# A change to a kernel

A Trainium2 kernel in raw Bass. Each change is traced through the code before it is run; then its result is given, and at the end why.

## The inputs

From the reference program:

~~~python
D_MODEL = 2048
BATCH = 1
SEQ = 512
DEPTH = 1
ATT_HEADS = 16
ATT_KV_HEADS = 2
HEAD_DIM = 64
ATT_WIDTH = ATT_HEADS * HEAD_DIM
KV_WIDTH = ATT_KV_HEADS * HEAD_DIM
WINDOW = 128
ATT_BLOCK = 128
ROT_DIM = HEAD_DIM // 4
ROPE_THETA = 500000.0
SSD_HEADS = 16
SSD_HEAD_DIM = 64
SSD_WIDTH = SSD_HEADS * SSD_HEAD_DIM
SSD_GROUPS = 2
SSD_STATE = 128
CONV_WIDTH = 4
SSD_CHUNK = 128
XBC_WIDTH = SSD_WIDTH + 2 * SSD_GROUPS * SSD_STATE
MIX_WIDTH = ATT_WIDTH + SSD_WIDTH
OFF_Q = ATT_WIDTH
OFF_K = OFF_Q + KV_WIDTH
OFF_V = OFF_K + KV_WIDTH
OFF_Z = OFF_V + SSD_WIDTH
OFF_XBC = OFF_Z + XBC_WIDTH
IN_WIDTH = OFF_XBC + SSD_HEADS
N_KEYS = 128
N_EXPERTS = N_KEYS * N_KEYS
PEER_HEADS = 8
PEER_KEY_DIM = 128
PEER_TOPK = 16
PEER_BLOCK = 128
ALPHA = (2.0 * DEPTH) ** 0.25
BETA = (8.0 * DEPTH) ** -0.25
LN_EPS = 1e-5
N_MOD = 6
kernel_name = "hymba_swa_ssd_peer_deepnorm_adaln"
_drawn_inputs = setup_inputs
def setup_inputs(seed: int = 0) -> dict:
    key = jax.random.key(seed)
    ks = jax.random.split(key, 24)
    f32 = jnp.float32
    nrm = lambda k, shape, s: jax.random.normal(k, shape, f32) * s
    half = PEER_KEY_DIM // 2
    dt0 = jnp.exp(jax.random.uniform(ks[7], (DEPTH, SSD_HEADS), f32, math.log(1e-3), math.log(1e-1)))
    dt_bias = dt0 + jnp.log(-jnp.expm1(-dt0))
    return {
        "x": nrm(ks[0], (BATCH, SEQ, D_MODEL), 1.0),
        "c": nrm(ks[1], (BATCH, D_MODEL), 1.0),
        "positions": jnp.broadcast_to(jnp.arange(SEQ, dtype=jnp.int32), (BATCH, SEQ)),
        "w_ada": nrm(ks[2], (DEPTH, D_MODEL, N_MOD * D_MODEL), 0.1 * D_MODEL ** -0.5),
        "b_ada": nrm(ks[3], (DEPTH, N_MOD * D_MODEL), 0.01),
        "w_in": nrm(ks[4], (DEPTH, D_MODEL, IN_WIDTH), D_MODEL ** -0.5),
        "conv_w": nrm(ks[5], (DEPTH, CONV_WIDTH, XBC_WIDTH), CONV_WIDTH ** -0.5),
        "conv_b": nrm(ks[6], (DEPTH, XBC_WIDTH), 0.01),
        "dt_bias": dt_bias,
        "a_log": jnp.log(jax.random.uniform(ks[8], (DEPTH, SSD_HEADS), f32, 1.0, 16.0)),
        "d_skip": 1.0 + nrm(ks[9], (DEPTH, SSD_HEADS), 0.01),
        "ssd_norm_w": 1.0 + nrm(ks[10], (DEPTH, SSD_WIDTH), 0.01),
        "attn_sinks": nrm(ks[11], (DEPTH, ATT_HEADS), 0.5),
        "w_out": nrm(ks[12], (DEPTH, MIX_WIDTH, D_MODEL), BETA * MIX_WIDTH ** -0.5),
        "ln1_g": 1.0 + nrm(ks[13], (DEPTH, D_MODEL), 0.01),
        "ln1_b": nrm(ks[14], (DEPTH, D_MODEL), 0.01),
        "peer_wq": nrm(ks[15], (DEPTH, D_MODEL, PEER_HEADS, PEER_KEY_DIM), D_MODEL ** -0.5),
        "peer_k1": nrm(ks[16], (DEPTH, N_KEYS, half), half ** -0.5),
        "peer_k2": nrm(ks[17], (DEPTH, N_KEYS, half), half ** -0.5),
        "peer_u": nrm(ks[18], (DEPTH, N_EXPERTS, D_MODEL), D_MODEL ** -0.5),
        "peer_v": nrm(ks[19], (DEPTH, N_EXPERTS, D_MODEL), BETA),
        "ln2_g": 1.0 + nrm(ks[20], (DEPTH, D_MODEL), 0.01),
        "ln2_b": nrm(ks[21], (DEPTH, D_MODEL), 0.01),
    }
def setup_inputs(seed=0):
    import zlib
    import numpy as np
    out = dict(_drawn_inputs(seed))
    spreads = {}
    factors = {'conv_b': 2.738,
     'd_skip': 4.076,
     'ssd_norm_w': 3.553,
     'attn_sinks': 7.692,
     'ln2_g': 5.741,
     'ln2_b': 5.526}
    for name, (base, spread) in spreads.items():
        noise = np.random.default_rng([zlib.crc32(name.encode()), seed]).standard_normal(out[name].shape)
        drawn = base * np.exp(spread * noise) if base else spread * noise
        out[name] = __import__('jax').numpy.asarray(drawn.astype(out[name].dtype))
    for name, factor in factors.items():
        out[name] = (out[name] * factor).astype(out[name].dtype)
    return out
~~~

## The kernel

This version passes the check below. Parts that the changes do not touch are left out, as marked.

~~~python
import math
from contextlib import ExitStack
import concourse.bass as bass
from concourse import mybir
P = 128
D = 2048
KT = D // P
S = 512
TB = S // P
HEADS, HD = 16, 64
KV = 2
GH = HEADS // KV
# ... lines 13 to 18 left out
KVW = 2 * KV * HD
SLICES = 8
MODS = 6
WIDTHS = (2, 2, 4, 4, 4)
CHUNKS = len(WIDTHS)
GROUPED = 4
CW = D // GROUPED
ADAS = 8
PH, PK = 8, 16
NKEY = 128
PICKS = PH * PK
# ... lines 30 to 32 left out
DB = TB - 1
DT = DB * P
GT = 4
GROUPS = NKEY // GT
UNIT = 1024
RAWS = 4
SLOTS = 4
TG = 16
# ... lines 41 to 47 stand in the diff
EXP_AT, COLS_AT, SC_AT = (12, 28, 53, 77), (19, 43, 67), (3, 19, 45)
GATES_AT = (34, 58, 82)
BATCHES = 2
GATES_FOR = P // OH // BATCHES
def share(c):
    return max(i for i, (start, _) in enumerate(SHARES) if start <= c)
def picks_to(c):
    ends = [start for start, _ in SHARES[1:]] + [GROUPS]
# ... lines 56 to 64 left out
K = 1024
HT = 0
WIN = 8 * K
WT = 22 * K
SPARE = 26 * K
QZ = 28 * K
GM = 0
# ... lines 72 to 77 left out
PARTS = 26 * K
WP, UP, HP = 2 * 2 * GT * DT, 2 * 2 * UNIT, 2 * KT * DT
LATE = PARTS + WP + UP + HP
ARENA = LATE + 2048
WINB = 3
# ... lines 83 to 93 left out
LATER_ACC = 44 * K
# ... lines 95 to 98 left out
TAIL = (DB, 0, 1, 2)
# ... lines 100 to 102 left out
X_PARTS = ((0, KS[2][0]), (KS[2][0], KT))
# ... lines 104 to 107 left out
LAST = {27: 4, 31: 3, 47: 5, **{n: 4 for n in range(Q0 + KT - 1, OUT, KT)}, **{n: 4 for n in range(OUT + 7, UNITS, 8)}}
# ... lines 109 to 113 left out
    return sum(places for at, places in LAST.items() if at <= n)
# ... lines 115 to 132 left out
G1_ROW, SC2_ROW, SH2_ROW = OUT, 183, 187
assert max(SUMS_AT) < SC2_ROW
class Steps:
    def __init__(self, engine, semaphore, base=0, held=None):
        self.engine, self.semaphore, self.base, self.held, self.n = engine, semaphore, base, held, 0
# ... lines 138 to 144 left out
    wide = ap.unsqueeze(axis)
# ... lines 146 to 148 left out
class Group:
    def __init__(self, kind, c, p=None, at_share=0):
        self.kind, self.c, self.p = kind, c, p
# ... lines 152 to 156 left out
        self.second = p is None and c == 1
    def val(self, times, plus=0):
        at = times * self.c + plus
        return at if self.p is None else self.p * (2 * times) + at
    def unit(self, j):
        if self.kind == "ahead":
            return self.val(2 * GT, j - 2 * GT)
        return self.val(4 * GT, j - 2 * GT * (AHEAD + 1))
    def picks(self):
        return SHARES[share(min(self.c, GROUPS - 1))][1] if self.p is None else self.n
    def sums(self):
        if self.p is not None:
            return self.n
        return SHARES[share(self.c - 1)][1] if self.c else 0
# ... lines 171 to 178 left out
    def slot(self, q):
        n = 2 * picks_to(self.c) if self.p is None else 2 * (self.n * self.c + self.base)
        return (n + q) % SLOTS
    def ring(self, q):
        at = self.slot(q)
# ... lines 184 to 187 left out
        at = times * (self.c // 2) + plus
# ... lines 189 to 195 left out
        if self.kind in ("first", "full"):
# ... lines 197 to 206 left out
def stream(engine, group):
    group(Group("start", 0))
    group(Group("ahead", 1))
    with engine.Fori(1, AHEAD // 2) as p:
        for c in range(2):
            group(Group("ahead", c, p))
    for i in range(1, len(SHARES)):
# ... lines 214 to 222 stand in the diff
                  ln2_g, ln2_b, out):
    with ExitStack() as ctx:
        def sb(name, shape, dt=F32):
            return ctx.enter_context(nc.sbuf_tensor(name, shape, dt))
        def sem(name):
            return ctx.enter_context(nc.semaphore(name))
        taken = {}
        def at(off, *dims, base=None):
            n = math.prod(dims)
            flat = (arena if base is None else base)[:, off:off + n]
            if len(dims) == 1:
                return flat
            names = "abcd"[:len(dims)]
            return flat.rearrange(f"p ({' '.join(names)}) -> p {' '.join(names)}", **dict(zip(names[1:], dims[1:])))
# ... lines 237 to 240 left out
        ident = sb("ident", [P, P])
# ... lines 242 to 249 left out
        mod_cols = sb("mod_cols", [P, MODS * KT])
# ... lines 251 to 261 left out
        turns = sb("turns", [P, 2, TB, NF])
        trig = sb("trig", [P, 2, TB, NF])
        dt_all = sb("dt_all", [P, TB, HEADS])
        da_all = sb("da_all", [P, TB, HEADS])
        dt_abs = sb("dt_abs", [P, TB, HEADS])
# ... lines 267 to 272 stand in the diff
            early("below_win_parts", [P, WPART])
            win_parts = early("win_parts", [P, WINB, 2, 512], F32R)
# ... lines 275 to 288 left out
        with nc.sbuf_tensor("arena", [P, ARENA], F32) as arena:
            pass
        below_parts = sb("below_parts", [P, PARTS])
        w_parts = sb("w_parts", [P, 2, 2, GT, DT], F32R)
        split = sb("split", [P, 2, 2, UNIT], F32R)
        h2_parts = sb("h2_parts", [P, 2, KT, DT], F32R)
# ... lines 295 to 300 stand in the diff
            return ps[:, i, :] if n == 1 else ps[:, i:i + n, :]
        def wide(i, *dims):
            flat = ps[:, :, :].rearrange("p b n -> p (b n)")[:, 512 * i:512 * i + math.prod(dims)]
            names = "abcd"[:len(dims)]
            return flat.rearrange(f"p ({' '.join(names)}) -> p {' '.join(names)}", **dict(zip(names[1:], dims[1:])))
# ... lines 306 to 343 left out
        m_t = at(ACC + K, GH, P)
        wt = at(WT, 4, 1024, base=below_parts)
# ... lines 346 to 351 stand in the diff
        late = LATE
        ids = place("d", late, TB, PICKS).bitcast(U32)
        gates = place("d", late, TB, PICKS)
        key_t = place("d", late, NKEY)
        stats = place("d", late, TB, 4, 6)
        mv = place("d", late, TB, 2)
        spread_of = place("d", late, TB)
        inv_root = place("d", late, TB)
# ... lines 360 to 364 left out
        h2_t = at(HT, KT, S, base=below_parts)
# ... lines 366 to 386 left out
        pre_raw = wt
# ... lines 388 to 390 left out
        raw = at(RAW, RAWS, UNIT, base=below_parts)
        gel = at(GEL, 2, DT, base=below_parts)
        h2_t_dense = h2_t[:, :, 0:DT]
        out4 = at(OUT4, TB, D)
        acc_v = out4[:, DB, :]
# ... lines 396 to 404 stand in the diff
        ada_full = [sem(f"ada_full{i}") for i in range(ADAS)]
        ada_used = sem("ada_used")
        win_full = [sem(f"win_full{i}") for i in range(WINB)]
        win_used = sem("win_used")
        win_high = sem("win_high")
        win_split = sem("win_split")
        h_high = sem("h_high")
        h_split = sem("h_split")
# ... lines 413 to 418 left out
        mod_ready = sem("mod_ready")
        h_ready = sem("h_ready")
        proj_done = sem("proj_done")
        proj_bank_free = sem("proj_bank_free")
        conv_ready = sem("conv_ready")
        silu_done = sem("silu_done")
        dve_own = sem("dve_own")
        act_own = sem("act_own")
        names = (
# ... lines 428 to 452 stand in the diff
        gm_full = [sem(f"gm_full{i}") for i in range(2)]
        block = ctx.enter_context(nc.Block())
        @block.sync
        def _(sp):
            sp.dma_start(c_tmp[:, :], c_cols[:, :]).then_inc(c_loaded, 16)
            for to, what in ((b_cols, b_ada_cols), (convw, conv_w), (convb, conv_b), (normw, norm_w), (pos_i, pos_cols)):
                sp.dma_start(to[:, :], what[:, :]).then_inc(small_loaded, 16)
# ... lines 460 to 469 left out
            for c in range(CHUNKS):
                for m in range(2):
                    for j in range(WIDTHS[c]):
                        ada_chunk_tile(c, m, j)
                    if m == 0 and c < 2:
                        first, end = X_PARTS[c]
                        sp.dma_start(h_cols[:, first:end, :], x_cols[:, first:end, :]).then_inc(x_loaded[c], 16)
            def later_load(n):
                m, k, tile = LATER[n // KT], n % KT, 2 * KT + n
                if n < 2 * KT:
                    sp.wait_ge(ada_used, tile - 3)
                    to, full = ada[:, n % 4, :], ada_full[n % 4]
                else:
                    if n >= 2 * KT + 2:
                        sp.wait_ge(ada_used, tile - 1)
                    to, full = later_ada[:, tile % 2, :], ada_full[tile % 2]
                sp.dma_start(to, w_ada[k * P:(k + 1) * P, m * D:(m + 1) * D]).then_inc(full, 16)
# ... lines 487 to 489 left out
            sp.dma_start(x1, x_rows.rearrange("(b p) d -> p b d", p=P)).then_inc(x1_loaded, 16)
            sp.dma_start(key_t, keys[:, :]).then_inc(key_loaded, 16)
# ... lines 492 to 506 stand in the diff
                    weights(slot, w_q[bass.ds(i * 4 + slot, 1), :, :].rearrange("a p n -> (a p) n"))
            sp.wait_ge(x1_ready, TB)
            sp.dma_start(x1_out[:, :, :], x1).then_inc(x1_moved, 16)
# ... lines 510 to 513 left out
            sp.wait_ge(q_ps, PH)
            v_tiles = v_tab.rearrange("(a b) d -> b a d", b=NKEY)
# ... lines 516 to 522 stand in the diff
                if n == GATES_AT[DB - 1] + 6:
                    sp.wait_ge(topk_done, TB)
                    for j in range(RAWS):
                        sp.dma_start(raw[:, j, :], v_tiles[j, :, 0:UNIT]).then_inc(raw_full[j], 16)
            for i in range(max(EARLY - 6 - GATES_AT[DB - 1], 0), GATES_FOR):
# ... lines 528 to 534 stand in the diff
                    sp.wait_ge(w_ready, g.val(GT, i - 1))
# ... lines 536 to 541 stand in the diff
                    buf = g.c % 2
                    sp.dma_start(gm[:, buf, :, :], gates_out[:, :, bass.ds(g.val(GT), GT), :].rearrange("p a b c -> p a (b c)"))\
                        .then_inc(gm_full[buf], 16)
                if g.kind == "start":
                    for i in range(GT):
                        read_back(g, i)
                for j, (table, i, half) in enumerate(g.units):
                    if g.kind == "ahead" and j % 2 == 0:
                        read_back(g, j // 2)
                    slot = j % RAWS
                    if g.second and j < RAWS:
                        continue
                    sp.wait_ge(unit_split, g.unit(j - RAWS + 1))
                    if table == "u":
                        what = u_units[bass.ds(g.val(2 * GT, 2 * i + half), 1), :, :]
                    else:
                        what = v_tiles[bass.ds(g.val(GT, i - GT), 1), :, half * UNIT:(half + 1) * UNIT]
# ... lines 559 to 567 stand in the diff
            sp.wait_ge(out_done, 16 * TB)
        @block.gpsimd
        def _(pool):
            def load(p):
                n, raw, full = 2 * p, win_raw[p % WINB], win_full[p % WINB]
# ... lines 573 to 608 left out
            for n in range(EARLY):
                pool.wait_ge(pre_high, n + 1)
                part = pre_parts[n % PRE_SPLITS]
# ... lines 612 to 617 left out
            def gathered(table, row, pick, slot):
# ... lines 619 to 626 left out
                ).then_inc(ring_full[slot], 16)
            def picked(sets, rows, picks, n):
                for c in range(sets):
                    for t, table in enumerate((u_tab, v_tab)):
                        for q in range(n):
                            at_row = 2 * n * c + t * n + q
# ... lines 633 to 638 stand in the diff
        def _(act):
            own = Steps(act, act_own)
            act.wait_ge(c_loaded, 16)
            nc.scalar.activation(c_act[:, :], c_tmp[:, :], ACT.Exp, scale=-1.0).then_inc(c_exp, 1)
# ... lines 643 to 664 left out
            def evict(n):
                for m in range(LAST[n]):
                    act.wait_ge(proj_done, placed(n - 1) + m + 1)
                    if n < LEFT:
                        tile = 4 * FIRST_UNITS[n][0] + m
                        to, what = x_raw[:, tile, :], ps[:, tile, :]
                    elif n < Q0:
                        to, what = (kvdt[:, m, :], ps[:, m, 0:KVW + HEADS]) if m < 4 else (x_raw[:, 7, :], ps[:, 4, :])
                    elif n < XB:
                        cols = (n - Q0) // KT * 512
                        to, what = q_rows[:, m, cols:cols + 512], ps[:, m, :]
                    elif n < Z0:
                        to, what = xb_raw[:, m, :], ps[:, m, :]
                    else:
                        cols = (n - Z0) // KT * 512
                        to, what = z_rows[:, m, cols:cols + 512], ps[:, m, :]
# ... lines 681 to 696 left out
            def segments_out(i):
                b, g = i // 2, i % 2
                act.wait_ge(m_ready, 2 * i)
                for c in range(2):
                    act.wait_ge(seg_ps, 2 * i + c + 1)
                    for h in range(4):
                        head = g * GH + 4 * c + h
                        ins = nc.scalar.activation(decay[:, c, h, :], ps[:, 4 + c, h * P:(h + 1) * P], ACT.Relu, scale=-1.0,
                                                   bias=acum[:, b, head:head + 1])
# ... lines 706 to 725 left out
            def beside(n):
# ... lines 727 to 735 left out
                if n in (64, 65):
                    half = n - 64
                    act.wait_ge(conv_ready, half + 1)
                    part = x_conv[:, 4 * half:4 * half + 4, :]
# ... lines 740 to 760 left out
                if n == SSD:
# ... lines 762 to 764 left out
                    nc.scalar.activation(z_rows[:, :, 0:512], z_rows[:, :, 0:512], ACT.Silu).then_inc(z_silu, 1)
                    act.wait_ge(cum_ready, 1)
# ... lines 767 to 772 stand in the diff
                if G1_ROW <= n < G1_ROW + 4:
                    row_out(g1b, n - G1_ROW, n - G1_ROW)
                if SC2_ROW <= n < SC2_ROW + 4:
                    row_out(sc2b, n - SC2_ROW, 4 + n - SC2_ROW)
# ... lines 777 to 815 left out
            def spread_root(m, n):
                act.wait_ge(var_ready, n + 1)
                own(nc.scalar.activation(inv_root[:, m:m + 1], spread_of[:, m:m + 1], ACT.Ln))
                nc.scalar.activation(inv_root[:, m:m + 1], inv_root[:, m:m + 1], ACT.Exp, scale=-0.5).then_inc(root_ready, 1)
            for m in range(TB):
# ... lines 821 to 829 stand in the diff
                nc.scalar.activation(q8[:, h, :], bank(h), ACT.Copy).then_inc(q8_ready, 1)
            act.wait_ge(h2_split, 1)
            act.wait_ge(x1_moved, 16)
            def scores(m):
                act.wait_ge(sc_ps, m + 1)
                if m:
# ... lines 836 to 842 stand in the diff
            def early_gelu(t):
                b = t % 2
                act.wait_ge(pre_used, 2 * t + 2)
                if t >= 2:
                    act.wait_ge(acts_stored[b], 16 * (t // 2))
                nc.scalar.activation(pre_gel[:, b, :], ps[:, 6 + b, 0:DT], ACT.Gelu).then_inc(pre_gelu, 1)
                act.wait_ge(pre_gelu, t + 1)
                act.dma_start(acts_out[t, :, :], pre_gel[:, b, :]).then_inc(acts_stored[b], 16)
# ... lines 851 to 861 left out
            for n in range(EARLY):
# ... lines 863 to 870 left out
                for m in range(DB):
                    if n == SC_AT[m]:
                        scores(m + 1)
                    if n == COLS_AT[m] + 1:
                        act.wait_ge(cols_ps, m + 1)
                        nc.scalar.activation(pick_cols[:, :, m * P:(m + 1) * P], ps[:, 4, 0:3 * P].rearrange("p (a b) -> p a b", a=3), ACT.Copy)\
# ... lines 877 to 879 left out
            def group(g):
                buf = g.c % 2
                for j in g.steps():
                    if g.units:
                        act.wait_ge(raw_full[j % RAWS], g.unit(0) * 4 + (16 * (j // RAWS + 1)))
# ... lines 885 to 897 stand in the diff
                            act.wait_ge(w_ready, g.val(GT, i - 1))
                            nc.scalar.activation(gel[:, i % 2, :], ps[:, 6 + i % 2, 0:DT], ACT.Gelu).then_inc(tile_gelu, 1)
                        if due == "high":
# ... lines 901 to 908 stand in the diff
            dve.wait_ge(c_exp, 1)
# ... lines 910 to 915 left out
            nc.vector.tensor_tensor(firsts[:, :], firsts[:, :], ident[:, 96:97], ALU.add).then_inc(firsts_set, 1)
# ... lines 917 to 928 left out
            two_pi, part = 2 * math.pi, 6.28125
# ... lines 930 to 937 left out
            for m in (1, 4):
                part = b_cols[:, m * KT:(m + 2) * KT]
# ... lines 940 to 1087 left out
            def spread(m):
                own(nc.vector.bn_aggr(mv[:, m, :], stats[:, m, :, :].rearrange("p a b -> p (a b)")))
                nc.vector.tensor_scalar(spread_of[:, m:m + 1], mv[:, m, 1:2], EPS, None, ALU.add).then_inc(var_ready, 1)
            def beside(n):
# ... lines 1092 to 1180 left out
                    if n == SEG + 3 * i + 2:
                        summed(i)
# ... lines 1183 to 1189 stand in the diff
                    own(nc.vector.tensor_tensor(sc2b, ln1gb, sc2b, ALU.mult))
                if n == SC2_ROW + 6:
                    own(nc.vector.tensor_scalar(ln1gb, ln1gb, ALPHA, None, ALU.mult))
                if n == SC2_ROW + 7:
                    own(nc.vector.tensor_scalar(ln1bb, ln1bb, ALPHA, None, ALU.mult))
# ... lines 1195 to 1215 left out
            def half_stats(m, row, n):
                for j in range(2 * n, 2 * n + 2):
                    ins = nc.vector.bn_stats(stats[:, m, j, :], row[:, j * 512:(j + 1) * 512])
                return ins
            def one_over_spread(m, n):
                y, v, t = inv_root[:, m:m + 1], spread_of[:, m:m + 1], root_part[:, m:m + 1]
                dve.wait_ge(root_ready, n + 1)
                own(nc.vector.scalar_tensor_tensor(t, y, v, y, ALU.mult, ALU.mult))
                own(nc.vector.tensor_scalar(t, t, -0.5, 1.5, ALU.mult, ALU.add))
                own(nc.vector.tensor_tensor(y, y, t, ALU.mult))
# ... lines 1226 to 1236 stand in the diff
                for values, _, source, _ in rows:
                    ins = nc.vector.max(values[:, 0:8], source)
# ... lines 1239 to 1325 left out
            def dot(g, q):
                slot = g.slot(q)
# ... lines 1328 to 1333 left out
            def weigh(g):
                n = g.sums()
                dve.wait_ge(gelu_done, g.val(1))
                dve.wait_ge(row_used, g.row(SLOTS - n))
                nc.vector.tensor_tensor(w4[:, 0:n], act4[:, 0:n], gates[:, DB, bass.ds(g.pick(-n), n)], ALU.mult).then_inc(picks_w, 1)
                dve.wait_ge(picks_w, g.val(1))
            def add_row(g, q):
                n = g.sums()
                slot = g.slot(q - n)
                dve.wait_ge(ring_full[slot], g.ring(q - n))
                dve.wait_ge(row_used, g.row(q - n + SLOTS))
# ... lines 1345 to 1359 stand in the diff
                    if g.units:
                        dve.wait_ge(high_done, g.unit(j + 1))
                        nc.vector.tensor_tensor(split[:, j % 2, 1, :], raw[:, j % RAWS, :], split[:, j % 2, 0, :].bitcast(F32), ALU.subtract)\
                            .then_inc(unit_split, 1)
                    for i, due in g.tiles_at(j):
                        if due == "made":
                            if g.kind in ("first", "full"):
                                dve.wait_ge(tile_gelu, g.val(GT, i + 1 + 2 - AHEAD * GT))
# ... lines 1368 to 1387 left out
                    sums, dots = PICK_STEPS["second" if g.second else g.kind, g.sums(), g.picks()]
# ... lines 1389 to 1392 left out
                    for q, step_at in enumerate(sums):
                        if step_at == j:
                            add_row(g, q)
# ... lines 1396 to 1427 stand in the diff
                w = WIDTHS[c]
                for j in range(w):
                    n = first_tile[c] + m * w + j
                    pe.wait_ge(ada_full[n % ADAS], 16 * (n // ADAS + 1))
                    if j == 0 and c and m == 0:
                        pe.wait_ge(mod_ready, c)
                    if j == 0 and m:
                        pe.wait_ge(ada_row, 2 * c + 1)
# ... lines 1436 to 1447 left out
            def later_part(n):
                i, k, tile = n // KT, n % KT, 2 * KT + n
                if n < 2 * KT:
                    what, full, count = ada[:, n % 4, :], ada_full[n % 4], 16 * (2 * KT // ADAS + n // 4 + 1)
                else:
                    what, full, count = later_ada[:, tile % 2, :], ada_full[tile % 2], 16 * (2 * KT // ADAS + 2 * KT // 4 + (n - 2 * KT) // 2 + 1)
# ... lines 1454 to 1462 left out
            def later_sums(i):
                from_acc = acc if i < 2 else later_acc
                pe.wait_ge(ada_row, 2 * CHUNKS + i + 1)
                for k in range(KT):
                    a, part = k // GROUPED, slice(k % GROUPED * P, (k % GROUPED + 1) * P)
# ... lines 1468 to 1470 left out
            def unit_at(n):
                k = k_of(n)
                first, last = (n - OUT) % 8 == 0 if n >= OUT else k == 0, n in LAST
# ... lines 1474 to 1509 left out
            def turn(dst, src):
                return nc.tensor.transpose(dst, src, ident[:, :])
# ... lines 1512 to 1590 left out
            def beside(n):
# ... lines 1592 to 1658 left out
                for b in range(TB):
                    done = SEG + 6 * b + 5
                    if n in (done + 4, done + 5):
# ... lines 1662 to 1667 stand in the diff
                if SH2_ROW <= n < SH2_ROW + 4:
                    row_part(3, n - SH2_ROW, 8 + n - SH2_ROW)
            pe.wait_ge(consts, 18)
            pe.wait_ge(firsts_set, 1)
# ... lines 1672 to 1686 left out
                beside(n)
            for m in range(TB):
# ... lines 1689 to 1700 stand in the diff
                        ins.then_inc(q_ps, 1)
                if k < KT - 1:
                    ins.then_inc(wt_used, 1)
            pe.wait_ge(key_loaded, 16)
            pe.wait_ge(q8_ready, PH)
            def scores(m):
                if m:
                    pe.wait_ge(sc_ready, m)
# ... lines 1709 to 1714 left out
            def unit(parts, b, half):
                high, low = parts[:, 0, :], parts[:, 1, :]
                for kk in range(8):
                    k = half * 8 + kk
                    cols = slice(kk * P, (kk + 1) * P)
                    for n, (lhs, rhs) in enumerate(((high, 0), (high, 1), (low, 0))):
                        ins = nc.tensor.matmul(ps[:, 6 + b, 0:DT], lhs[:, cols], h2_parts[:, rhs, k, :],
                                               start=k == 0 and n == 0, stop=k == KT - 1 and n == 2)
                return ins
# ... lines 1724 to 1744 left out
            for n in range(EARLY):
# ... lines 1746 to 1748 left out
                unit(pre_parts[n % PRE_SPLITS], n // 2 % 2, n % 2).then_inc(pre_used, 1)
                for m in range(DB):
                    if n == COLS_AT[m]:
                        turned(m)
                    if m + 2 < TB and n == SC_AT[m] + 1:
                        scores(m + 2)
# ... lines 1755 to 1777 stand in the diff
                        ins = unit(split[:, j % 2, :, :], i % 2, half)
                    else:
                        high, low = split[:, j % 2, 0, :], split[:, j % 2, 1, :]
                        pe.wait_ge(w_ready, g.val(GT, i + 1 - GT))
                        for m in range(DB):
                            if i == 0 and not (g.second and (half == 0 or m == 0)):
                                pe.wait_ge(v_read, g.val(2 * DB, (half - 2) * DB + m - DB + (0 if g.kind == "ahead" else 1)))
                            for n, (lhs, rhs) in enumerate(((0, high), (0, low), (1, high))):
                                for b in range(2):
                                    ins = nc.tensor.matmul(ps[:, g.bank_of(half, m) + b, :], w_parts[:, buf, lhs, i, m * P:(m + 1) * P], rhs[:, b * 512:(b + 1) * 512],
                                                           start=i == 0 and n == 0, stop=i == GT - 1 and n == 2)
                    ins.then_inc(unit_used, 1)
# ... lines 1790 to 1844 left out
~~~

## The check

Each version is built for the chip and then run in the instruction-level simulator with its race detector on. The run must end, and the outputs must be finite and agree with the reference within bounds. A version can fail by a data race, a semaphore race, a deadlock, NaN or inf, wrong values, a read of memory that it has not written, or a refusal by the build. The simulator fills memory that was never written with NaN and refuses most reads of bytes that still belong to an earlier tile.

## Change 1, to the kernel above

~~~diff
--- before.py
+++ after.py
@@ -41,7 +41,7 @@
 OH = 8
 HOTS = 4
 AHEAD = 12
-SHARES = ((0, 2), (AHEAD, 5), (28, 6))
+SHARES = ((0, 2), (AHEAD, 5), (16, 6), (30, 0))
 MOST = max(n for _, n in SHARES)
 EARLY = 2 * GT * AHEAD
 PRE_RAWS, PRE_SPLITS = 4, 3
@@ -214,9 +214,10 @@
         start, end = SHARES[i][0], SHARES[i + 1][0] if i + 1 < len(SHARES) else GROUPS
         group(Group("first" if i == 1 else "full", start))
         group(Group("full", start + 1))
-        with engine.Fori(start // 2 + 1, end // 2) as p:
-            for c in range(2):
-                group(Group("full", c, p, i))
+        if end > start + 2:
+            with engine.Fori(start // 2 + 1, end // 2) as p:
+                for c in range(2):
+                    group(Group("full", c, p, i))
     group(Group("last", GROUPS))
 def decoder_layer(nc, x_rows, x_cols, c_cols, pos_cols, w_ada, b_ada_cols, w_slices, conv_w, conv_b,
                   dt_bias, a_log, d_skip, norm_w, sinks, w_out, ln1_g, ln1_b, w_q, keys, u_units, u_tab, v_tab,
@@ -267,6 +268,8 @@
         var = sb("var", [P, KV])
         root = sb("root", [P, KV])
         root_t = sb("root_t", [P, KV])
+        h2_gain = sb("h2_gain", [P, KT])
+        h2_shift = sb("h2_shift", [P, KT])
         with ExitStack() as first:
             def early(name, shape, dt=F32):
                 return first.enter_context(nc.sbuf_tensor(name, shape, dt))
@@ -295,6 +298,7 @@
         sb("above_parts", [P, ARENA - LATE])
         gates_out = nc.dram_tensor("gates_by_expert", (P, DT // TG, NKEY, TG), F32, kind="Internal").ap()
         acts_out = nc.dram_tensor("acts_ahead", (AHEAD * GT, P, DT), F32, kind="Internal").ap()
+        g2_out = nc.dram_tensor("gate_row", (KT, P), F32, kind="Internal").ap()
         x1_out = nc.dram_tensor("x1_rows", (P, TB, D), F32, kind="Internal").ap()
         ps = ctx.enter_context(nc.psum_tensor("ps", [P, 8, 512], F32))
         def bank(i, n=1):
@@ -346,6 +350,7 @@
         g1b, sc2b, sh2b = at(G1, D), at(SC2, D), at(SH2, D)
         h2 = at(WIN + 3 * D, TB, D)
         tmp2 = at(SPARE, D)
+        ln1_tiles = arena[0:KT, SPARE:SPARE + 2 * P].rearrange("p (a b) -> p a b", a=2)
         mixed = at(LATE, 512)
         x1 = at(X1, TB, D)
         ln1gb, ln1bb = (at(LN1 + i * D, D) for i in range(2))
@@ -396,9 +401,10 @@
         h2_now = h2[:, DB, :]
         ring = [at(o, D) for o in (RING, RING + D, WT, WT + D)]
         assert RING + 2 * D <= WIN + 3 * D + DB * D
-        g2b = at(GM, D)
-        x1_back = at(PARTS + WP + UP, TB, D)
-        ln2gb, ln2bb = (at(PARTS + WP + UP + (TB + i) * D, D) for i in range(2))
+        x1_db, ln2gb, g2b, ln2bb = ring
+        x1_back = at(PARTS + WP + UP, DB, D)
+        gated_part = at(PARTS + WP + UP + DB * D, UNIT)
+        gate_tile = arena[0:KT, LATER_ACC:LATER_ACC + P]
         small_loaded = sem("small_loaded")
         c_loaded = sem("c_loaded")
         x_loaded = [sem(f"x_loaded{i}") for i in range(2)]
@@ -428,25 +434,24 @@
             "dt_in dt_log a_exp k_roped kt_ps kt_ready q_roped qt_ps q_ready lg_done lg_read mx_ready exp_done pt_ps pt_ready "
             "pv_done att_out yt_ps yt_high yt_low cum_ps cum_ready ssd_exp xs_ps xs_ready xb_silu bc_ps bc_ready xw_ready seg_ps "
             "seg_exp m_ready y_ps state_new y_summed y_gated ss_ready y_rows yn_ps yn_read yn_high yn_low z_silu row_ps "
-            "row_ready wt_used mix_read x1_loaded ln1_loaded key_loaded h2_ready h2t_ps h2t_ready q_ps q8_ready sc_ps sc_ready "
+            "row_ready wt_used mix_read x1_loaded ln1_loaded key_loaded h2_ready h2t_ps h2t_ready h2t_upper ln1_turned q_ps q8_ready sc_ps sc_ready "
             "sc_used pair_sub pair_exp topk_done row_used idx_copied dots_done gelu_done x1_moved h2_high h2_split parts_read "
             "cols_ps cols_ready hot_ready g_ps g_staged pre_high pre_split pre_used pre_gelu high_done unit_split unit_used "
-            "tile_gelu w_made w_high w_ready v_read picks_w tail_loaded tail_row tail_row_ready ada_row firsts_set x1_ready y_ready "
+            "tile_gelu w_made w_high w_ready v_read picks_w tail_loaded gate_row_ps gate_row gate_stored ada_row firsts_set x1_ready y_ready "
             "out_done var_ready root_ready"
         )
         (dt_in, dt_log, a_exp, k_roped, kt_ps, kt_ready, q_roped, qt_ps, q_ready, lg_done, lg_read, mx_ready, exp_done, pt_ps,
          pt_ready, pv_done, att_out, yt_ps, yt_high, yt_low, cum_ps, cum_ready, ssd_exp, xs_ps, xs_ready, xb_silu, bc_ps,
          bc_ready, xw_ready, seg_ps, seg_exp, m_ready, y_ps, state_new, y_summed, y_gated, ss_ready, y_rows, yn_ps, yn_read, yn_high,
          yn_low, z_silu, row_ps, row_ready, wt_used, mix_read, x1_loaded, ln1_loaded, key_loaded, h2_ready,
-         h2t_ps, h2t_ready, q_ps, q8_ready, sc_ps, sc_ready, sc_used, pair_sub, pair_exp, topk_done, row_used, idx_copied,
+         h2t_ps, h2t_ready, h2t_upper, ln1_turned, q_ps, q8_ready, sc_ps, sc_ready, sc_used, pair_sub, pair_exp, topk_done, row_used, idx_copied,
          dots_done, gelu_done, x1_moved, h2_high, h2_split, parts_read, cols_ps, cols_ready, hot_ready, g_ps, g_staged,
          pre_high, pre_split, pre_used, pre_gelu, high_done, unit_split, unit_used, tile_gelu, w_made, w_high, w_ready, v_read,
-         picks_w, tail_loaded, tail_row, tail_row_ready, ada_row, firsts_set, x1_ready, y_ready, out_done, var_ready,
+         picks_w, tail_loaded, gate_row_ps, gate_row, gate_stored, ada_row, firsts_set, x1_ready, y_ready, out_done, var_ready,
          root_ready) = map(sem, names.split())
-        wt_full = [sem(f"wt_full{i}") for i in range(4)]
+        wt_slot_full = [sem(f"wt_slot_full{i}") for i in range(4)]
         ring_full = [sem(f"ring_full{i}") for i in range(SLOTS)]
         g_stored = [sem(f"g_stored{i}") for i in range(2)]
-        pre_full = [sem(f"pre_full{i}") for i in range(RAWS)]
         acts_stored = [sem(f"acts_stored{i}") for i in range(2)]
         gel_full = [sem(f"gel_full{i}") for i in range(2)]
         raw_full = [sem(f"raw_full{i}") for i in range(RAWS)]
@@ -492,15 +497,18 @@
             for n in range(2 * KT, 3 * KT + 4):
                 later_load(n)
             sp.wait_ge(proj_done, placed(OUT2 - 1))
-            for to, what in ((ln1gb, ln1_g), (ln1bb, ln1_b)):
+            for i, (to, what) in enumerate(((ln1gb, ln1_g), (ln1bb, ln1_b))):
                 sp.dma_start(to, what[0:1, :].to_broadcast([P, D])).then_inc(ln1_loaded, 16)
+                sp.dma_start(ln1_tiles[:, i, :], what[0:1, :].rearrange("a (k p) -> (a k) p", p=P)).then_inc(ln1_loaded, 16)
             for n in range(3 * KT + 4, 4 * KT):
                 later_load(n)
             def weights(slot, what):
-                sp.dma_start(wt[:, slot, :], what).then_inc(wt_full[slot], 16)
+                sp.dma_start(wt[:, slot, :], what).then_inc(wt_slot_full[slot], 16)
             sp.wait_ge(yn_low, 2 * TB)
             for slot in range(4):
                 weights(slot, w_q[slot, :, :])
+            sp.wait_ge(gate_row, 1)
+            sp.dma_start(g2_out[:, :], gate_tile).then_inc(gate_stored, 16)
             with sp.Fori(1, 4) as i:
                 for slot in range(4):
                     sp.wait_ge(wt_used, i * 4 + (slot - 3))
@@ -516,7 +524,7 @@
             for n in range(EARLY):
                 if n >= PRE_RAWS:
                     sp.wait_ge(pre_split, n - PRE_RAWS + 1)
-                sp.dma_start(pre_raw[:, n % PRE_RAWS, :], u_units[n, :, :]).then_inc(pre_full[n % PRE_RAWS], 16)
+                sp.dma_start(pre_raw[:, n % PRE_RAWS, :], u_units[n, :, :]).then_inc(wt_slot_full[n % PRE_RAWS], 16)
                 for m in range(DB):
                     if 0 <= n - 6 - GATES_AT[m] < GATES_FOR:
                         store_gates(m, n - 6 - GATES_AT[m])
@@ -528,7 +536,7 @@
                 store_gates(DB - 1, i)
             for i in range(2):
                 sp.wait_ge(g_stored[i], 16 * (DT // TG // 2))
-                sp.wait_ge(acts_stored[i], 16 * (AHEAD * GT // 2))
+                sp.wait_ge(acts_stored[i], 16 * (GT // 2))
             sp.wait_ge(x1_moved, 16)
             def read_back(g, i):
                 if not (g.kind == "start" and i < 2):
@@ -536,6 +544,16 @@
                 sp.dma_start(gel[:, i % 2, :], acts_out[bass.ds(g.val(GT, i), 1), :, :].rearrange("a p n -> (a p) n"))\
                     .then_inc(gel_full[i % 2], 16)
             def group(g):
+                if g.second:
+                    for i in range(2):
+                        sp.wait_ge(acts_stored[i], 16 * (AHEAD * GT // 2))
+                if g.kind == "full" and g.p is None and g.c == GROUPS - 1:
+                    sp.wait_ge(row_used, 2 * PICKS + SLOTS)
+                    sp.wait_ge(gate_stored, 16)
+                    sp.dma_start(x1_db, x1_out[:, DB, :]).then_inc(tail_loaded, 16)
+                    sp.dma_start(g2b, g2_out.rearrange("(a k) p -> a (k p)", a=1).to_broadcast([P, D])).then_inc(tail_loaded, 16)
+                    for to, what in ((ln2gb, ln2_g), (ln2bb, ln2_b)):
+                        sp.dma_start(to, what[0:1, :].to_broadcast([P, D])).then_inc(tail_loaded, 16)
                 if g.kind != "last":
                     if not (g.kind == "start" or g.second):
                         sp.wait_ge(w_made, g.val(GT, -GT))
@@ -559,9 +577,7 @@
                     sp.dma_start(raw[:, slot, :], what.rearrange("a p n -> (a p) n")).then_inc(raw_full[slot], 16)
             stream(sp, group)
             sp.wait_ge(unit_used, Group("last", GROUPS).unit(0))
-            sp.dma_start(x1_back, x1_out[:, :, :]).then_inc(x1_moved, 16)
-            for to, what in ((ln2gb, ln2_g), (ln2bb, ln2_b)):
-                sp.dma_start(to, what[0:1, :].to_broadcast([P, D])).then_inc(tail_loaded, 16)
+            sp.dma_start(x1_back, x1_out[:, 0:DB, :]).then_inc(x1_moved, 16)
             for n, m in enumerate(TAIL):
                 sp.wait_ge(y_ready, n + 1)
                 sp.dma_start(out[m * P:(m + 1) * P, :], out4[:, m, :]).then_inc(out_done, 16)
@@ -633,6 +649,8 @@
                             gathered(table, rows + at_row, picks + (n * c + q), at_row % SLOTS)
             for at_share, (start, n) in enumerate(SHARES):
                 end = SHARES[at_share + 1][0] if at_share + 1 < len(SHARES) else GROUPS
+                if not n:
+                    continue
                 with pool.Fori(0, (end - start) // 2) as i:
                     picked(2, i * (4 * n) + 2 * picks_to(start), i * (2 * n) + picks_to(start), n)
         @block.scalar
@@ -767,6 +785,9 @@
                     nc.scalar.activation(ea, acum, ACT.Exp)
                     nc.scalar.activation(cdec, alast, ACT.Exp)
                     nc.scalar.activation(dte, dte, ACT.Exp).then_inc(ssd_exp, 1)
+                if n == SC2_ROW + 3:
+                    act.wait_ge(gate_row_ps, 1)
+                    nc.scalar.activation(gate_tile, ps[0:KT, 6, 0:P], ACT.Copy).then_inc(gate_row, 1)
                 if n == OUT:
                     act.wait_ge(proj_bank_free, placed(OUT - 1))
                     nc.scalar.activation(z_rows[:, :, 512:], z_rows[:, :, 512:], ACT.Silu).then_inc(z_silu, 1)
@@ -821,9 +842,14 @@
                 spread_root(m, TB + m)
             for m in range(TB):
                 act.wait_ge(h2t_ps, m + 1)
-                nc.scalar.activation(h2_t[:, :, m * P:(m + 1) * P], wide(4 * (m % 2), KT, P), ACT.Copy).then_inc(h2t_ready, 1)
+                for k in range(KT // 2):
+                    ins = nc.scalar.activation(h2_t[:, k, m * P:(m + 1) * P], wide(4 * (m % 2), KT, P)[:, k, :], ACT.Identity,
+                                               scale=h2_gain[:, k:k + 1], bias=h2_shift[:, k:k + 1])
+                ins.then_inc(h2t_ready, 1)
             act.wait_ge(h2t_ready, TB)
+            act.wait_ge(h2t_upper, TB)
             act.wait_ge(x1_ready, TB)
+            act.wait_ge(gate_stored, 16)
             nc.scalar.activation(h2_parts[:, 0, :, :], h2_t_dense, ACT.Copy).then_inc(h2_high, 1)
             for h in range(PH):
                 act.wait_ge(q_ps, h + 1)
@@ -836,7 +862,7 @@
                     act.wait_ge(sc_used, m)
                 nc.scalar.activation(sc, wide(0, 2, PH, NKEY), ACT.Copy).then_inc(sc_ready, 1)
             def early_high(n):
-                act.wait_ge(pre_full[n % PRE_RAWS], 16 * (n // PRE_RAWS + 1))
+                act.wait_ge(wt_slot_full[n % PRE_RAWS], 16 * (KT // 4 + n // PRE_RAWS + 1))
                 if n >= PRE_SPLITS:
                     act.wait_ge(pre_used, n - PRE_SPLITS + 1)
                 nc.scalar.activation(pre_parts[n % PRE_SPLITS][:, 0, :], pre_raw[:, n % PRE_RAWS, :], ACT.Copy).then_inc(pre_high, 1)
@@ -885,13 +911,11 @@
                         if not (g.second and j < 2):
                             act.wait_ge(unit_used, g.unit(j - 1))
                         nc.scalar.activation(split[:, j % 2, 0, :], raw[:, j % RAWS, :], ACT.Copy).then_inc(high_done, 1)
-                    if j == (3 if g.second else 0) and g.kind != "start":
+                    if j == (3 if g.second else 0) and g.sums():
                         act.wait_ge(dots_done, g.val(1))
                         nc.scalar.activation(act4[:, 0:g.sums()], act4[:, 0:g.sums()], ACT.Gelu).then_inc(gelu_done, 1)
-                    if g.kind == "last" and j in (1, 3):
-                        half = j // 2
-                        act.wait_ge(tail_row, half + 1)
-                        nc.scalar.activation(g2b[:, half * 1024:(half + 1) * 1024], wide(6, 1024), ACT.Copy).then_inc(tail_row_ready, 1)
+                    if g.kind == "full" and g.p is None and g.c == GROUPS - 1 and j == 9:
+                        spread_root(DB, 2 * TB)
                     for i, due in g.tiles_at(j):
                         if due == "gelu":
                             act.wait_ge(unit_used, g.unit(g.units.index(("u", i, 1)) + 1))
@@ -901,8 +925,8 @@
                             act.wait_ge(w_made, g.val(GT, i + 1))
                             nc.scalar.activation(w_parts[:, buf, 0, i, :], gel[:, i % 2, :], ACT.Copy).then_inc(w_high, 1)
             stream(act, group)
-            for n, m in enumerate(TAIL):
-                spread_root(m, 2 * TB + n)
+            for n, m in enumerate(TAIL[1:]):
+                spread_root(m, 2 * TB + 1 + n)
         @block.vector
         def _(dve):
             own = Steps(dve, dve_own)
@@ -1183,7 +1207,11 @@
                 if n == OUT:
                     dve.wait_ge(x1_loaded, 16)
                 if n == SC2_ROW + 4:
-                    dve.wait_ge(ln1_loaded, 2 * 16)
+                    dve.wait_ge(ln1_loaded, 4 * 16)
+                    dve.wait_ge(ln1_turned, 1)
+                    own(nc.vector.tensor_tensor(h2_gain[:, :], ps[:, 5, 0:KT], mod_cols[:, 4 * KT:5 * KT], ALU.mult))
+                    own(nc.vector.tensor_tensor(h2_shift[:, :], ps[:, 5, KT:2 * KT], mod_cols[:, 4 * KT:5 * KT], ALU.mult))
+                    own(nc.vector.tensor_tensor(h2_shift[:, :], h2_shift[:, :], mod_cols[:, 3 * KT:4 * KT], ALU.add))
                     dve.wait_ge(row_ready, 8)
                     own(nc.vector.tensor_tensor(tmp2, ln1bb, sc2b, ALU.mult))
                 if n == SC2_ROW + 5:
@@ -1226,11 +1254,22 @@
             def affine(to, m, row, gain, shift):
                 own(nc.vector.scalar_tensor_tensor(to, row, mv[:, m, 0:1], gain, ALU.subtract, ALU.mult))
                 return nc.vector.scalar_tensor_tensor(to, to, inv_root[:, m:m + 1], shift, ALU.mult, ALU.add)
-            def conditioned(m):
+            def normalised(m):
                 one_over_spread(m, TB + m)
-                affine(h2[:, m, :], m, x1[:, m, :], sc2b, sh2b).then_inc(h2_ready, 1)
+                nc.vector.tensor_scalar(h2[:, m, :], x1[:, m, :], mv[:, m, 0:1], inv_root[:, m:m + 1], ALU.subtract, ALU.mult).then_inc(h2_ready, 1)
+            def upper_half(m):
+                dve.wait_ge(h2t_ps, m + 1)
+                for k in range(KT // 2, KT):
+                    ins = nc.vector.tensor_scalar(h2_t[:, k, m * P:(m + 1) * P], wide(4 * (m % 2), KT, P)[:, k, :],
+                                                  h2_gain[:, k:k + 1], h2_shift[:, k:k + 1], ALU.mult, ALU.add)
+                ins.then_inc(h2t_upper, 1)
             for m in range(TB):
-                conditioned(m)
+                normalised(m)
+                if m:
+                    upper_half(m - 1)
+            upper_half(DB)
+            own(nc.vector.tensor_tensor(h2_now, h2_now, sc2b, ALU.mult))
+            own(nc.vector.tensor_tensor(h2_now, h2_now, sh2b, ALU.add))
             for m in range(TB):
                 affine(x1[:, m, :], m, x1[:, m, :], ln1gb, ln1bb).then_inc(x1_ready, 1)
             def best16(rows, step, used=None):
@@ -1345,15 +1384,36 @@
                 nc.vector.scalar_tensor_tensor(acc_v, ring[slot], w4[:, q:q + 1], acc_v, ALU.mult, ALU.add).then_inc(row_used, 1)
             PICK_STEPS = {("start", 0, 2): ((), ()), ("second", 2, 2): ((4, 5), (6, 7)), ("ahead", 2, 2): ((2, 3), (5, 6)), ("first", 2, 5): ((4, 5), (7, 8, 12, 13, 14)),
                           ("full", 5, 5): ((0, 4, 5, 6, 7), (8, 12, 13, 14, 15)), ("full", 5, 6): ((0, 4, 5, 6, 7), (8, 11, 12, 13, 14, 15)),
-                          ("full", 6, 6): ((0, 3, 4, 5, 6, 7), (8, 11, 12, 13, 14, 15)), ("last", 6, 6): ((0, 1, 2, 3, 5, 6), ())}
+                          ("full", 6, 0): ((0, 3, 4, 5, 6, 7), ()), ("full", 0, 0): ((), ()),
+                          ("full", 6, 6): ((0, 3, 4, 5, 6, 7), (8, 11, 12, 13, 14, 15)), ("last", 0, 0): ((), ())}
             def first_half(m):
                 if m == 0:
-                    dve.wait_ge(tail_row_ready, 2)
                     dve.wait_ge(x1_moved, 32)
                     dve.wait_ge(v_read, (2 * GROUPS - 1) * DB)
                 part = out4[:, m, 0:UNIT]
                 own(nc.vector.tensor_tensor(part, part, g2b[:, 0:UNIT], ALU.mult))
                 own(nc.vector.tensor_tensor(part, part, x1_back[:, m, 0:UNIT], ALU.add))
+                half_stats(m, out4[:, m, :], 0)
+            def second_prepared(m):
+                part = out4[:, m, UNIT:]
+                own(nc.vector.tensor_tensor(part, part, g2b[:, UNIT:], ALU.mult))
+                own(nc.vector.tensor_tensor(part, part, x1_back[:, m, UNIT:], ALU.add))
+            def gathered_block(j):
+                if j == 5:
+                    dve.wait_ge(tail_loaded, 4 * 16)
+                    dve.wait_ge(row_used, 2 * PICKS + SLOTS)
+                    own(nc.vector.tensor_tensor(acc_v, acc_v, g2b, ALU.mult))
+                if j == 6:
+                    own(nc.vector.tensor_tensor(acc_v, acc_v, x1_db, ALU.add))
+                if j == 7:
+                    half_stats(DB, acc_v, 0)
+                    own(half_stats(DB, acc_v, 1))
+                    spread(DB)
+                if j == 12:
+                    finished(DB)
+            def finished(m):
+                one_over_spread(m, 2 * TB + TAIL.index(m))
+                affine(out4[:, m, :], m, out4[:, m, :], ln2gb, ln2bb).then_inc(y_ready, 1)
             def group(g):
                 buf = g.c % 2
                 for j in g.steps():
@@ -1396,32 +1456,26 @@
                     for q, step_at in enumerate(dots):
                         if step_at == j:
                             dot(g, q)
+                    if g.kind == "full" and g.p is None and g.c == GROUPS - 1:
+                        gathered_block(j)
                     if g.kind == "last" and j >= 5:
                         first_half(j - 5)
             stream(dve, group)
+            for m in range(DB):
+                second_prepared(m)
             def second_half(m):
                 dve.wait_ge(unit_used, Group("last", GROUPS).unit(8))
                 part = out4[:, m, UNIT:]
-                own(nc.vector.tensor_tensor(part, part, wide(2 * m, UNIT), ALU.add))
-                own(nc.vector.tensor_tensor(part, part, g2b[:, UNIT:], ALU.mult))
-                own(nc.vector.tensor_tensor(part, part, x1_back[:, m, UNIT:], ALU.add))
-                half_stats(m, out4[:, m, :], 0)
+                own(nc.vector.tensor_tensor(gated_part, wide(2 * m, UNIT), g2b[:, UNIT:], ALU.mult))
+                own(nc.vector.tensor_tensor(part, part, gated_part, ALU.add))
                 own(half_stats(m, out4[:, m, :], 1))
                 spread(m)
-            def finished(m):
-                one_over_spread(m, 2 * TB + TAIL.index(m))
-                affine(out4[:, m, :], m, out4[:, m, :], ln2gb, ln2bb).then_inc(y_ready, 1)
-            dve.wait_ge(row_used, 2 * PICKS + SLOTS)
-            own(nc.vector.tensor_tensor(acc_v, acc_v, g2b, ALU.mult))
-            own(nc.vector.tensor_tensor(acc_v, acc_v, x1_back[:, DB, :], ALU.add))
-            half_stats(DB, acc_v, 0)
-            own(half_stats(DB, acc_v, 1))
-            spread(DB)
-            dve.wait_ge(tail_loaded, 2 * 16)
-            for m in range(DB):
-                second_half(m)
-                finished(TAIL[m])
-            finished(TAIL[DB])
+            second_half(0)
+            second_half(1)
+            finished(0)
+            second_half(2)
+            finished(1)
+            finished(2)
         @block.tensor
         def _(pe):
             def chunk_part(c, m):
@@ -1662,6 +1716,13 @@
                         turn_normed(b, n - done - 4)
                 if G1_ROW <= n < G1_ROW + 4:
                     row_part(2, n - G1_ROW, n - G1_ROW)
+                if n == SC2_ROW + 2:
+                    pe.wait_ge(ln1_loaded, 4 * 16)
+                    for i in range(2):
+                        ins = nc.tensor.transpose(ps[:, 5, i * KT:(i + 1) * KT], ln1_tiles[:, i, :], ident[0:KT, 0:KT])
+                    ins.then_inc(ln1_turned, 1)
+                    pe.wait_ge(mod_ready, CHUNKS + MODS - 2)
+                    turn(ps[0:KT, 6, 0:P], mod_cols[:, 5 * KT:6 * KT]).then_inc(gate_row_ps, 1)
                 if SC2_ROW <= n < SC2_ROW + 4:
                     pe.wait_ge(mod_ready, CHUNKS + MODS - 2)
                     row_part(4, n - SC2_ROW, 4 + n - SC2_ROW)
@@ -1689,12 +1750,14 @@
                 pe.wait_ge(h2_ready, m + 1)
                 if m >= 2:
                     pe.wait_ge(h2t_ready, m - 1)
+                    pe.wait_ge(h2t_upper, m - 1)
                 for k in range(KT):
                     ins = turn(wide(4 * (m % 2), KT, P)[:, k, :], h2[:, m, k * P:(k + 1) * P])
                 ins.then_inc(h2t_ps, 1)
             pe.wait_ge(h2t_ready, TB)
+            pe.wait_ge(h2t_upper, TB)
             for k in range(KT):
-                pe.wait_ge(wt_full[k % 4], 16 * (k // 4 + 1))
+                pe.wait_ge(wt_slot_full[k % 4], 16 * (k // 4 + 1))
                 for h in range(PH):
                     ins = nc.tensor.matmul(bank(h), wt[:, k % 4, h * P:(h + 1) * P], h2_t[:, k, :], start=k == 0, stop=k == KT - 1)
                     if k == KT - 1:
@@ -1755,23 +1818,12 @@
                     if 0 <= n - GATES_AT[m] < GATES_FOR:
                         for i in range(BATCHES):
                             gates_by_expert(m, BATCHES * (n - GATES_AT[m]) + i)
-            def second_gate(half):
-                for k in range(8):
-                    c = 5 * KT + half * 8 + k
-                    ins = nc.tensor.matmul(wide(6, 8, P)[:, k, :], mod_cols[:, c:c + 1].to_broadcast([P, P]), ident[:, :], start=True, stop=True)
-                ins.then_inc(tail_row, 1)
             def group(g):
                 buf = (g.c - 1) % 2
-                if g.kind == "last":
-                    pe.wait_ge(tile_gelu, (GROUPS - AHEAD) * GT + 2)
-                    second_gate(0)
                 for j, (table, i, half) in enumerate(g.units):
                     pe.wait_ge(unit_split, g.unit(j + 1))
                     if g.kind == "first" and j == 0:
                         pe.wait_ge(v_read, 2 * DB * (AHEAD - 1) - DB)
-                    if g.kind == "last" and j == 2:
-                        pe.wait_ge(tail_row_ready, 1)
-                        second_gate(1)
                     if table == "u":
                         if half == 0:
                             pe.wait_ge(tile_gelu, g.val(GT, i + 1 - AHEAD * GT))
~~~

### Trace

1. Hunks in order.
- SHARES becomes `((0, 2), (AHEAD, 5), (16, 6), (30, 0))`; `stream` skips an empty `Fori`.
- New SBUF `h2_gain`, `h2_shift` [128,16]; DRAM `g2_out`; `ln1_tiles` at SPARE; `gate_tile` at LATER_ACC.
- Tail buffers `x1_db, ln2gb, g2b, ln2bb` alias the four ring slots; `x1_back` shrinks to DB rows; `gated_part` follows it.
- `wt_full` and `pre_full` merge into `wt_slot_full`; new semaphores `h2t_upper`, `ln1_turned`, `gate_row_ps`, `gate_row`, `gate_stored`.
- sync: ln1 tile loads, gate store, earlier start-group read-back, tail loads in group 31.
- gpsimd: zero share skipped. scalar: gate eviction, Identity affine, new `spread_root` place.
- vector: gain/shift, `normalised`/`upper_half`, `gathered_block`, split tail. tensor: two small transposes at `SC2_ROW + 2` into banks 5 and 6, `second_gate` gone.

2. Shares. 12·2 + 4·5 + 14·6 = 128 = PICKS. `stream` gives 12, 13, `Fori(7, 8)` for 14–15; 16, 17, `Fori(9, 15)` for 18–29; 30, 31 without a loop; then last 32. Keys: group 12 (first,2,5), 13 (full,5,5), 16 (full,5,6), 17 (full,6,6), 30 (full,6,0), 31 (full,0,0), last (last,0,0). All stand in `PICK_STEPS`.

3. Do the ring slots agree between gpsimd and vector? gpsimd uses `at_row % SLOTS` from zero per share, so 2·picks_to(start) must divide by 4: 0, 48, 88. It does. Group 13: vector 2·29 = 58, slot 2; gpsimd 2·5 = 10, slot 2. Trips are 6, 2, 7. The looped `base` is left out, as are the lines that call `weigh`; "start" already had empty sums, so an empty tuple must be handled there for that kind at least.

4. scalar's `if ... and g.sums()` waits `dots_done` only where there are sums: groups 1 to 30. Group 30 needs 30, from dots in groups up to 29. Groups 31 and last wait for nothing, and no dots occur after 29. The counts meet.

5. `wt_slot_full`. Each slot takes 4 weight loads (KT/4), then early loads; scalar waits `16 * (KT // 4 + n // PRE_RAWS + 1)`, first 80. Could an early load meet a tensor-engine weight wait? sync waits `q_ps` PH first, so those waits are past. Within a slot, the next early load waits `pre_split`, after the previous one landed. One DMA at a time per slot, which the Trainium skill's DMA page asks for.

6. `acts_stored` at 16·(GT//2) = 32. Could increments of later stores make 32 early? `early_gelu(t)` waits `16 * (t // 2)` before storing, so the parity-0 store of t=4 is issued only once 32 has come. 32 on both parities means tiles 0–3, precisely what the start group reads. Group 1 then waits 384 before further tiles. Whether `gel` shares bytes with `pre_gel` is left out (GEL and the placement of `pre_gel` are not printed). This is the loosest place in the change.

7. ln1 tiles. Four loads of 16: waits of `4 * 16` are full counts. Does the tensor engine wait at n=185 for something that depends on itself? sync's loads sit behind `proj_done, placed(OUT2 - 1)`, but so do the later w_ada loads that feed `mod_ready` 9, already waited at n=183. No cycle. `ln1_tiles` shares SPARE with `tmp2`, written by vector only after `ln1_turned`. Earlier use of SPARE is not printed.

8. Transposes: [16,128] with `ident[0:KT, 0:KT]` to [128,16]; [128,16] to [16,128]. Both are F32 and at partition 0. Vector's multiply takes one PSUM input. Which banks `row_part` uses at 183–190 is left out; a clash on bank 5 or 6 cannot be shown. Later, h2 transposes for m=1 write banks 4–7 after `h2_ready` 2, itself after vector's gain reads and, through `root_ready`, after scalar's gate eviction.

9. Gate path: `gate_tile` at 44K lies inside h2_parts (36K–48K), in its second half. vector writes that half next, behind scalar's `h2_high`, and `act.wait_ge(gate_stored, 16)` ahead of that closes it. Against `later_acc`: the transpose follows `mod_ready` 9, so the sums are finished. sync's store follows `gate_row`. Element k·128+p of `g2_out` is mod_cols[p, 80+k], the order of the row.

10. h2. `normalised` writes (x1−mean)·inv_root; gain ln1_g·scale and shift ln1_b·scale+shift2 match `sc2b`'s later `ln1gb·sc2b` and `tmp2`, taken before the ALPHA scaling. scalar reads k 0–7, two banks; vector k 8–15, the other two: no bank collision. The tensor engine waits both counts m−1 before reusing banks. Vector order normalised(0), normalised(1), upper(0)... : transposition 2 needs upper 1 only, issued after normalised(1). No cycle.

11. `h2_now` is rewritten in place after `upper_half(DB)`, which waited `h2t_ps` 4, so the transposes have read it. `sc2b`/`sh2b` are now read later; can they be overwritten? h2_parts waits `x1_ready`, issued after those reads, and the query weights already overlapped such reads before. h2_t readers shown on scalar and tensor wait `h2t_upper`.

12. Group 31 loads: sync waits `row_used` 2·128+4 = 260, reached at group 30 j=7. sync leaves group 30 after `unit_split` of about j=12, so it does not starve vector. Every ring slot has been consumed. Each source is complete: `x1_moved` 16, `gate_stored` 16. Vector waits the full 64.

13. Vector j=5, 6, 7 then `spread` raises var_ready to 9; scalar at j=9 waits 2·TB+1 = 9, gives root_ready 9; vector uses it at j=12. Vector's j ≤ 7 needs high copies scalar made before j=9. No cycle. `own` separates the dependent vector steps.

14. Tail: `x1_back` 6144 + `gated_part` 1024 fit the 12288 words, loaded after `unit_used` for the last group's start, when h2_parts is finished with. `second_prepared` computes acc·g2+x1, then `second_half` adds psum·g2: the same sum. First-half stats come after both first-half updates. Counts: var_ready 10–12 against `2 * TB + 1 + n`; root_ready via TAIL.index 1–3; y_ready order 3, 0, 1, 2. The removed `tail_row` waits went with their producer.

15. Weighing: no printed line shows a fault. The riskiest new access is the early `gel` read-back, closed as to data by the serial stores in `early_gelu`; its placement, bank use by `row_part`, and SPARE's earlier use are unseen. The forecast is a pass, with a data race the likeliest alternative.

Verdict before the run: it passes the check (chance of passing: 77 in 100).

### Result

The version passed the check. It also gave the right result on a Trainium2 chip.

## Why change 1 passed

A near version failed with a semaphore race:

~~~text
SemaphoreRace: SP (I-520) increments semaphore 251:raw_full2 from 352 to 368 and is not ordered after Activation (I-4333)'s wait for it >= 352, which can be met by SP (I-510) (incremented it to 352) and also by this update: on hardware the wait may pass after either.
~~~

From that version to this one (the hunks that bear on the fault; 4 others are left out):

~~~diff
--- before.py
+++ after.py
@@ -526,5 +525,5 @@
                 if n >= PRE_RAWS:
                     sp.wait_ge(pre_split, n - PRE_RAWS + 1)
-                sp.dma_start(pre_raw[:, n % PRE_RAWS, :], u_units[n, :, :]).then_inc(raw_full[n % PRE_RAWS], 16)
+                sp.dma_start(pre_raw[:, n % PRE_RAWS, :], u_units[n, :, :]).then_inc(wt_slot_full[n % PRE_RAWS], 16)
                 for m in range(DB):
                     if 0 <= n - 6 - GATES_AT[m] < GATES_FOR:
@@ -864,5 +863,5 @@
                 nc.scalar.activation(sc, wide(0, 2, PH, NKEY), ACT.Copy).then_inc(sc_ready, 1)
             def early_high(n):
-                act.wait_ge(raw_full[n % PRE_RAWS], 16 * (n // PRE_RAWS + 1))
+                act.wait_ge(wt_slot_full[n % PRE_RAWS], 16 * (KT // 4 + n // PRE_RAWS + 1))
                 if n >= PRE_SPLITS:
                     act.wait_ge(pre_used, n - PRE_SPLITS + 1)
@@ -909,5 +908,5 @@
                 for j in g.steps():
                     if g.units:
-                        act.wait_ge(raw_full[j % RAWS], g.unit(0) * 4 + (16 * (j // RAWS + 1 + EARLY // RAWS)))
+                        act.wait_ge(raw_full[j % RAWS], g.unit(0) * 4 + (16 * (j // RAWS + 1)))
                         if not (g.second and j < 2):
                             act.wait_ge(unit_used, g.unit(j - 1))
~~~

The semaphores for the early unit loads are the place where this version could most easily have broken. It counts those loads on `wt_slot_full`, after the four weight loads per slot. Weight and early loads are ordered there: `sp.wait_ge(q_ps, PH)` precedes the early loads, and `sp.wait_ge(pre_split, n - PRE_RAWS + 1)` keeps each reload behind the previous unit's use. So `16 * (KT // 4 + n // PRE_RAWS + 1)` has one possible meeting increment.

The near version counted early loads on `raw_full`. At `n == GATES_AT[DB - 1] + 6`, that is n = 88, sync also preloads `v_tiles` into `raw` with increments of `raw_full[j]`, not waiting for the pending early copies. In slot 2 the load of n = 86 is the 22nd, giving 352. The preload of j = 2 gives 368, and of the early splits sync had waited only for `pre_split` 85, which covers units 0 to 84. Its wait for `topk_done` does not name unit 86 either, and the message reports that scalar's wait for 352 was not ordered before the increment to 368. That most likely matches I-510, I-520 and I-4333 in the message.

Here `raw_full` starts from the preload alone, so its wait drops `EARLY // RAWS`. The rule comes from the message: a later increment must be ordered after a wait that it could also meet, or after the increments that the wait counts.

The trace in hindsight. The forecast was right. Step 5 decided it: it asked whether loads of two uses on `wt_slot_full` could meet each other's waits and closed that with `q_ps` and `pre_split`. It did not mention the `raw_full` preload at n = 88, whose separation is the other half of the safety.

Step 1 is false in one count: "two small transposes at `SC2_ROW + 2`"; there are three, two into bank 5 and one into bank 6.

Steps 3, 6, 7, 8 and 15 left doubts on unprinted lines: how `weigh` is called, where `pre_gel` lies, the earlier use of SPARE and the banks of `row_part`. The passing run settles these as far as the simulator checks. The correct chip result supports it.

To carry over. When loads of two phases are counted on one semaphore, check each phase boundary, including preloads issued inside the earlier loop, for an increment that is ordered neither after the pending wait it could satisfy nor after the increments that wait counts.
